# A change to a kernel

A Trainium2 kernel in raw Bass. Each change is traced through the code before it is run; then its result is given, and at the end why.

## The inputs

From the reference program:

~~~python
D_MODEL = 1024
BATCH = 1
SEQ = 512
DEPTH = 2
D_FF = 2816
MLSTM_HEADS = 4
MLSTM_HEAD_DIM = 64
MLSTM_WIDTH = MLSTM_HEADS * MLSTM_HEAD_DIM
MLSTM_CHUNK = 64
SSM_HEADS = 8
SSM_HEAD_DIM = 64
SSM_WIDTH = SSM_HEADS * SSM_HEAD_DIM
SSM_STATE = 128
SSM_GROUPS = 2
SSM_CONV = 4
SSM_CONV_DIM = SSM_WIDTH + 2 * SSM_GROUPS * SSM_STATE
SSM_CHUNK = 128
DIFF_HEADS = 4
DIFF_QK_DIM = 32
DIFF_V_DIM = 64
DIFF_WIDTH = DIFF_HEADS * DIFF_V_DIM
Q_BLOCK = 128
REL_BUCKETS = 32
REL_MAX_DIST = 128
D_MIX = MLSTM_WIDTH + SSM_WIDTH + DIFF_WIDTH
IN_SPLIT_SIZES = (MLSTM_WIDTH, MLSTM_WIDTH, MLSTM_WIDTH, MLSTM_WIDTH, MLSTM_HEADS, MLSTM_HEADS,
                  SSM_WIDTH, SSM_CONV_DIM, SSM_HEADS,
                  2 * DIFF_HEADS * DIFF_QK_DIM, 2 * DIFF_HEADS * DIFF_QK_DIM, DIFF_WIDTH)
D_IN = sum(IN_SPLIT_SIZES)
NORM_EPS = 1e-6
DEPTH_2 = 1
GRID_W = 64
CTX_LEN = 256
MIX_WIDTH = D_MODEL
DN_WIDTH = MIX_WIDTH // 2
DN_HEADS = 4
DN_HEAD_DIM = DN_WIDTH // DN_HEADS
def setup_inputs(seed=0):
    out = dict(first_inputs(seed))
    for name, value in second_inputs(seed + 1).items():
        if name != "x":
            out[name + "_2"] = value
    return out
def setup_inputs(seed=0):
    import zlib
    import numpy as np
    out = dict(_drawn_inputs(seed))
    spreads = {}
    factors = {'ssm_conv_b': 5.277,
     'ctx_2': 6.973,
     'c_ctx_2': 8.0,
     'b_mod_2': 8.0,
     'norm1_2': 8.0,
     'norm2_2': 8.0,
     'a_log_2': 3.73,
     'dn_norm_2': 8.0,
     'pool_scale_2': 4.297,
     'norm_f_2': 2.827}
    for name, (base, spread) in spreads.items():
        noise = np.random.default_rng([zlib.crc32(name.encode()), seed]).standard_normal(out[name].shape)
        drawn = base * np.exp(spread * noise) if base else spread * noise
        out[name] = __import__('jax').numpy.asarray(drawn.astype(out[name].dtype))
    for name, factor in factors.items():
        out[name] = (out[name] * factor).astype(out[name].dtype)
    return out
~~~

## The kernel

This version passes the check below. Parts that the changes do not touch are left out, as marked.

~~~python
import numpy as np
import concourse.bass as bass
import concourse.mybir as mybir
from concourse.alu_op_type import AluOpType as ALU
F32 = mybir.dt.float32
FR = mybir.dt.float32r
U32 = mybir.dt.uint32
ACT = mybir.ActivationFunctionType
AX = mybir.AxisListType.X
T = 512
D = 1024
FF = 2816
# ... lines 13 to 17 left out
SLOT = 2048
CONSTS = ["ident", "one", "b32", "GT", "LE", "LT", "GE", "NEGU", "bd"]
def const_arrays():
# ... lines 21 to 33 left out
    nf = np.maximum(n, 1).astype(np.float32)
# ... lines 35 to 59 left out
    out, at = {}, 0
# ... lines 61 to 67 left out
    def tick(self, key, by=1):
        self.n += by
        assert self.value.setdefault(key, self.n) == self.n, key
        return self.sem, by
    def at(self, key):
        return self.sem, (self.value.get(key, 1) if self.k.counting else self.value[key])
# ... lines 74 to 76 left out
    def tick(self, key, by=1):
        return self.count.tick((self.name, key), by)
    def at(self, key):
        return self.count.at((self.name, key))
# ... lines 81 to 83 left out
    def wait_ge(self, *points):
        for sem, v in points:
            if self.seen.get(sem.name, 0) < v:
                self.seen[sem.name] = v
                self.h.wait_ge(sem, v)
# ... lines 89 to 91 left out
class Ring:
    def __init__(self, k, name, slots, before=None):
        self.slots, self.count, self.released = slots, 0, {}
        self.landed = [k.count(f"{name}{i}") for i in range(len(slots))]
        self.before = before or {}
    def reserve(self, m):
        self.count += m
        return self.count - m
    def load(self, e, n, src, w=SLOT):
# ... lines 101 to 108 left out
    def at(self, n):
        return self.landed[n % len(self.slots)].at(n)
    def slot(self, n, w=SLOT):
# ... lines 112 to 114 left out
def mm3(e, out, l, r, start, stop):
    mm(e, out, l[0], r[0], start, False)
    mm(e, out, l[0], r[1], False, False)
    return mm(e, out, l[1], r[0], False, stop)
def tt(e, out, a, b, op):
    return e.h.tensor_tensor(out, a, b, op)
# ... lines 121 to 124 left out
def stt(e, out, a, s, b, op0, op1):
    return e.h.scalar_tensor_tensor(out, a, s, b, op0, op1)
def act(e, out, a, f, bias=0.0, scale=1.0, acc=None):
    if acc is not None:
        return e.h.activation(out, a, f, bias=bias, scale=scale, accum_out=acc)
    return e.h.activation(out, a, f, bias=bias, scale=scale)
def v3(ap, a):
    return ap.rearrange("p (a b) -> p a b", a=a)
def v4(ap, a, b):
    return ap.rearrange("p (a b c) -> p a b c", a=a, b=b)
class Space:
    def __init__(self, *regions):
        self.regions, self.used = regions, [0] * len(regions)
    def get(self, n):
        n = (n + 7) // 8 * 8
        for i, r in enumerate(self.regions):
            if self.used[i] + n <= r.shape[1]:
                self.used[i] += n
                return r[:, self.used[i] - n:self.used[i]]
        raise MemoryError(n)
# ... lines 145 to 151 stand in the diff
        al = self.al
        self.ring = Ring(self, "w_landed", [al(SLOT) for _ in range(NSLOT)])
        self.kst = al(128 * len(CONSTS))
        self.K = {n: self.kst[:, i * 128:(i + 1) * 128] for i, n in enumerate(CONSTS)}
        self.CO = {n: i * 128 for i, n in enumerate(CONSTS)}
# ... lines 157 to 161 left out
        self.xT = v3(al(4096), 8)
        self.hTf = al(4096)
        self.hT = v3(self.hTf, 8)
        self.rstd = al(512)
# ... lines 166 to 170 left out
        self.two = [al(512), al(512)]
# ... lines 172 to 185 left out
    def at(self, a, n, dt=F32):
        h = self.nc.alloc_sbuf_tensor_at(f"b{self.nbuf}", [128, n], dt, offset=MEM_AT + 4 * a)
        self.nbuf += 1
        self.where[h.name] = a
        return h[:, :]
    def al(self, n):
        a = self.top
        self.top += (n + 7) // 8 * 8
        assert self.top <= self.NM, (self.top, self.NM)
        return self.at(a, n)
    def reset(self, to=None):
        self.top = self.base if to is None else to
    def fr(self, ap):
        return self.at(self.where[ap.tensor.name] + ap.offset, ap.shape[1], FR)
    def parts(self, hi, lo, n=512):
        h, l = v3(self.fr(hi), 8), v3(self.fr(lo), 8)
        return lambda k: (h[:, k, 0:n], l[:, k, 0:n])
    def col(self, n, i=0, w=1):
        return self.cols[:, self.coff[n][0] + i:self.coff[n][0] + i + w]
# ... lines 205 to 209 left out
class Stage:
    def __init__(self, k, kind, name):
        self.k, self.name = k, name
        self.P, self.S, self.V, self.G = (Part(k.count(f"{kind}_{n}"), name) for n in ("sums", "acts", "vecs", "pools"))
        self.ends = []
    def enter(self, e):
        for c, key in self.before.ends:
            e.wait_ge(c.at(key))
# ... lines 218 to 221 left out
class Item:
# ... lines 223 to 228 stand in the diff
        self.ulo = [fr(region[:, 2048 * i + 1024:2048 * i + 2048]) for i in range(3)]
    def add(self, kind, src, w, tag, nf=8):
# ... lines 231 to 250 stand in the diff
        it = self.items[i]
        return self.P.at(("sum", i + 1 if it.kind == "tok" and it.half == 0 else i))
# ... lines 253 to 260 stand in the diff
        e.wait_ge(self.S.at(("hi", i)))
        tt(e, lo, src, hi.bitcast(F32), ALU.subtract).then_inc(*self.V.tick(("lo", i)))
        if self.items[i].half:
            self.k.ring.released[self.items[i].n] = [(self.V, ("lo", i))]
    def fm_pe(self, e, i, bank, n, src, ready, order=range(8)):
        hi, lo, _ = self.views(i)
        e.wait_ge(self.V.at(("lo", i)))
        for k in order:
            e.wait_ge(ready(k))
            t = mm3(e, bank[:, 0:n], (hi[:, k, :], lo[:, k, :]), src(k), k == order[0], k == order[-1])
        t.then_inc(*self.P.tick(("sum", i)))
    def tok_pe(self, e, i, bank, src, ready):
        half = self.items[i].half
        w = [self.views(j) for j in (i - half, i - half + 1)]
        e.wait_ge(self.V.at(("lo", i - half + 1)))
        for t in (2 * half, 2 * half + 1):
            c = slice(t * 128, t * 128 + 128)
            for k in range(8):
                hi, lo, _ = w[k // 4]
# ... lines 280 to 283 left out
        p.then_inc(*self.P.tick(("sum", i)))
    def stat_act(self, e, k, src, there):
        n = src.shape[1]
        out = self.k.two[k % 2] if k else self.k.nacc
        e.wait_ge(there)
        if k > 2:
            e.wait_ge(self.V.at(("add", k - 2)))
        act(e, out[:, 0:n], src, ACT.Square).then_inc(*self.S.tick(("sq", k)))
    def stat_dve(self, e, k, src):
# ... lines 293 to 296 left out
        tt(e, acc, acc, self.k.two[k % 2][:, 0:src.shape[1]], ALU.add).then_inc(*self.V.tick(("add", k)))
    def norm_pe(self, e, bank, n, there):
        e.wait_ge(there)
        mm(e, bank[:, 0:n], self.k.K["one"], self.k.nacc[:, 0:n]).then_inc(*self.P.tick("norm"))
# ... lines 301 to 308 left out
    def scale_act(self, e, n, dst, full=None):
        r = self.k.rstd[:, 0:n]
        e.wait_ge(self.V.at("recip"))
        act(e, r, r, ACT.Sqrt).then_inc(*self.S.tick("rstd"))
        for k in range(8):
            e.wait_ge(self.V.at(("scaled", k)))
            e.h.copy(dst(k)[0], self.norm_tmp(k, n, full)).then_inc(*self.S.tick(("nhi", k)))
    def scale_dve(self, e, n, src, dst, scale_col, shift_col=None, full=None):
        r = self.k.rstd[:, 0:n]
        e.wait_ge(self.S.at("rstd"))
        for k in range(9):
            if k < 8:
                tmp = self.norm_tmp(k, n, full)
                if k > 1:
                    e.wait_ge(self.V.at(("h", k - 2)))
                t = stt(e, tmp, src[:, k, :], scale_col(k), r, ALU.mult, ALU.mult)
                if shift_col is not None:
                    t.then_inc(*self.V.tick(("unshifted", k)))
                    e.wait_ge(self.V.at(("unshifted", k)))
                    t = ts(e, tmp, tmp, shift_col(k), ALU.add)
                t.then_inc(*self.V.tick(("scaled", k)))
            if k:
                j = k - 1
                e.wait_ge(self.S.at(("nhi", j)))
                tt(e, dst(j)[1], self.norm_tmp(j, n, full), dst(j)[0].bitcast(F32), ALU.subtract).then_inc(
                    *self.V.tick(("h", j)))
    def small_pe(self, e, bank, w, n, src):
        hi, lo = (v3(x[:, 128 * w:128 * w + 128], 8) for x in (self.k.swh, self.k.swl))
# ... lines 337 to 351 left out
class Modulation(Stage):
# ... lines 353 to 365 left out
    def bank(self, j):
        return self.k.bank[1 + j % 7]
# ... lines 368 to 416 left out
    def act(self, e):
        k, A, nc = self.k, self.k.A, self.k.nc
        e.h.dma_start(k.cols, A["cols"]).then_inc(*self.dma["cols"].tick(0, 16))
        e.h.dma_start(k.kst, A["k_const"]).then_inc(*self.dma["k_const"].tick(0, 16))
        e.h.dma_start(k.sel[0:4, :], A["k_sel"]).then_inc(*self.dma["k_sel"].tick(0, 16))
        e.h.dma_start(k.rows, A["rows"]).then_inc(*self.dma["rows"].tick(0, 16))
        e.h.dma_start(self.smw, A["smallw"]).then_inc(*self.dma["smallw"].tick(0, 16))
        e.wait_ge(self.dma["cols"].at(0))
        act(e, self.tmp, k.col("c", 0, 16), ACT.Tanh, scale=0.5).then_inc(*self.S.tick("tanh"))
        self.consts(e)
        e.h.dma_start(self.xt0, A["x"].rearrange("(t p) d -> p t d", p=128)).then_inc(*self.dma["x"].tick(0, 16))
        e.h.copy(k.swh, self.smw).then_inc(*self.S.tick("swh"))
        self.evict(e, 1)
        yield
# ... lines 431 to 444 left out
        for dst, at, c, n in ((k.A1, 8, 0, "norm1"), (k.A2, 32, 0, "norm2"), (k.Ac, 8, 1, "norm1")):
# ... lines 446 to 453 left out
        self.raw, self.cn, self.ctmp, self.tile0, self.dst, self.scale = raw, n, tmp, tile0, dst, scale
# ... lines 455 to 477 left out
        act(e, y, x, ACT.Tanh, scale=0.5).then_inc(*self.S.tick(("ctanh", i)))
# ... lines 479 to 499 left out
class Delta(Stage):
    def __init__(self, k, name, nt, kT, Kt, Vt, qT, ab, O, inputs, al=None):
        super().__init__(k, "delta", name)
        al = al or k.al
        self.nt, self.kT, self.Kt, self.Vt, self.qT, self.ab, self.O, self.inputs = nt, kT, Kt, Vt, qT, ab, O, inputs
        w8 = lambda: v3(al(8 * nt), nt)
        self.a, self.beta, self.x, self.e_, self.u, self.d = (w8() for _ in range(6))
        self.nb, self.eg, self.bg, self.tail, self.etot = (w8() for _ in range(5))
# ... lines 508 to 527 left out
    def pe(self, e):
        k, P, S, V, G, K, J = self.k, self.P, self.S, self.V, self.G, self.k.K, self.J
        B, nt, n8 = k.bank, self.nt, 8 * self.nt
# ... lines 531 to 540 left out
        for s in range(nt):
# ... lines 542 to 565 left out
            for lev in range(6):
                for j in J:
# ... lines 568 to 571 left out
                    else:
                        hi = 256 if lev == 0 else 384
# ... lines 574 to 583 left out
            for j in J:
                lo, hi = self.half(j)
# ... lines 586 to 609 left out
    def act(self, e):
        k, P, S, V, G = self.k, self.P, self.S, self.V, self.G
        nt, n8, B = self.nt, 8 * self.nt, k.bank
# ... lines 613 to 616 left out
        act(e, self.e_, self.d, ACT.Exp, scale=-1.0).then_inc(*S.tick("exp"))
# ... lines 618 to 624 left out
        act(e, self.e_, self.e_, ACT.Exp, scale=-1.0).then_inc(*S.tick("bexp"))
# ... lines 626 to 632 left out
        for s in range(nt):
# ... lines 634 to 656 left out
            for j in self.J:
                lo = self.half(j)[0]
# ... lines 659 to 669 left out
    def dve(self, e):
        k, P, S, V, G, K = self.k, self.P, self.S, self.V, self.G, self.k.K
        nt, B = self.nt, k.bank
# ... lines 673 to 702 left out
        for s in range(nt):
# ... lines 704 to 745 left out
            for j in self.J:
                e.wait_ge(P.at((s, j, "state")))
                st = k.ctxS[:, j, :]
                stt(e, st, st, self.sc(self.etot, s, j), B[j][:, 0:128], ALU.mult, ALU.add).then_inc(
                    *V.tick((s, j, "state")))
                if self.qT is not None:
                    o = self.O[:, self.tile(s, j), (j % 4) * 128:(j % 4) * 128 + 128]
                    stt(e, o, B[j][:, 128:256], self.sc(self.eg, s, j), o, ALU.mult, ALU.add).then_inc(
# ... lines 754 to 758 left out
        k, S, V, G = self.k, self.S, self.V, self.G
# ... lines 760 to 773 left out
class Context(Conv):
    def __init__(self, k):
        super().__init__(k, "ctx", "ctx")
        al = k.al
# ... lines 778 to 784 left out
        self.hp = k.parts(k.hTf, k.low, 256)
# ... lines 786 to 788 left out
                       lambda i: self.kT[:, i, :] if i < 4 else self.vT[:, i - 4, :], lambda i: 1.0 if i < 4 else None)
# ... lines 790 to 795 stand in the diff
        for i in range(8):
            self.load_sp(e, i)
        yield
    def bank(self, i):
        return self.k.bank[2 + i % 4]
    def turn(self, m):
        t = m % 2
        src, dst = (self.kT, self.Kt) if m < 2 else (self.vT, self.Vt)
# ... lines 804 to 807 left out
        k, P, S, V = self.k, self.P, self.S, self.V
# ... lines 809 to 834 left out
    def act(self, e):
        k, P, S, V = self.k, self.P, self.S, self.V
        self.enter(e)
        e.h.dma_start(self.ct, k.A["ctx"].rearrange("(t p) d -> p t d", p=128)).then_inc(*self.dma.tick(0, 16))
        for c in range(8):
            if c % 2:
                e.wait_ge(P.at(("fm", c)))
                e.h.copy(self.cT[:, c, :], k.bank[c % 7][:, 0:256]).then_inc(*S.tick(("fm", c)))
            self.stat_act(e, c, self.cT[:, c, :], self.fm_there(c))
        self.scale_act(e, 256, self.hp)
        self.split_act(e, 0)
        self.split_act(e, 1)
        for i in range(8):
            if i + 2 < 8:
                self.split_act(e, i + 2)
            self.put_act(e, i, self.bank(i), P.at(("sum", i)))
            if 0 < i <= 4:
                self.finish_act(e, i - 1)
            self.conv_act(e, i)
        for m in (1, 3):
            e.wait_ge(P.at(("turn", m)))
            e.h.copy(self.turn(m)[1], k.bank[m][:, :]).then_inc(*S.tick(("turn", m)))
        yield
    def dve(self, e):
        k, P, S, V = self.k, self.P, self.S, self.V
# ... lines 860 to 883 left out
class Start(Stage):
    stat_act, stat_dve = Dense.stat_act, Dense.stat_dve
# ... lines 886 to 902 left out
    def act(self, e):
        k, A = self.k, self.k.A
        self.enter(e)
        e.h.dma_start(self.oh[0:32, :], A["k_oh"]).then_inc(*self.dma["k_oh"].tick(0, 16))
        e.h.dma_start(self.rb[0:32, :], A["rel_bias"]).then_inc(*self.dma["rel_bias"].tick(0, 16))
# ... lines 908 to 913 stand in the diff
        self.enter(e)
        for m, (h, c0, n) in enumerate(self.pieces()):
            e.wait_ge(self.P.at(("F", m)), self.dma["k_neg"].at(0))
            tt(e, self.F[:, h, c0:c0 + n], k.bank[m][:, 0:n], self.neg[:, c0:c0 + n], ALU.add).then_inc(
# ... lines 918 to 924 stand in the diff
        e.wait_ge(self.V.at(("F", 7)))
        e.h.dma_start(k.Fd.ap().rearrange("h p x -> p h x"), self.F).then_inc(*self.dma["F_out"].tick(0, 16))
        e.wait_ge(self.dma["F_out"].at(0))
        src = bass.AP(tensor=k.Fd, offset=127, ap=[[639, 128], [128 * 640, 4], [1, 512]])
# ... lines 929 to 1001 stand in the diff
        k, P, S, V = self.k, self.P, self.S, self.V
        self.enter(e)
        for name, i in self.steps():
# ... lines 1005 to 1026 stand in the diff
        self.enter(e)
        for name, i in self.steps():
# ... lines 1029 to 1053 stand in the diff
    EARLY, LATE = (0, 1, 6), (7, 2, 3, 4, 5)
    def __init__(self, k, l):
        super().__init__(k, "mix", f"mix{l}")
        al = k.al
        k.reset()
        self.l, self.nt = l, 4
# ... lines 1060 to 1087 left out
        self.hp = k.parts(k.hTf, k.low)
        self.order = self.EARLY + self.LATE
        fr = lambda a: [(k.fr(a[:, i:i + 512]), k.fr(a[:, i + 512:i + 1024])) for i in range(0, a.shape[1] - 1023, 1024)]
        self.opp = dict(zip(self.order, fr(dq) + fr(x) + fr(y[:, 0:1024])))
        self.items = []
# ... lines 1093 to 1099 left out
        for i, (kind, blk) in enumerate((("z", 10), ("z", 11), ("mo", 9))):
            self.add("fm", win[2 + i], SLOT, ("xbc", i))
            self.add("tok", win[blk], SLOT, (kind, i % 2))
        self.add("fm", win[5], SLOT, ("xbc", 3))
        self.np = len(self.items)
# ... lines 1105 to 1125 stand in the diff
            elif i == 1:
                yield "gates", 0
# ... lines 1128 to 1173 left out
                yield "turn", 7
# ... lines 1175 to 1182 stand in the diff
        n = 2 * blk + half
# ... lines 1184 to 1191 left out
    def bank(self, i):
        if i >= self.np:
            return 4 + (i - self.np) % 4
        return 4 + self.nth(i) % 2
# ... lines 1196 to 1210 left out
        k, P, S, V, K, B = self.k, self.P, self.S, self.V, self.k.K, self.k.bank
# ... lines 1212 to 1334 left out
        k, P, S, V, B = self.k, self.P, self.S, self.V, self.k.bank
# ... lines 1336 to 1365 left out
    def diff_act(self, e, n):
        P, S, V, B = self.P, self.S, self.V, self.k.bank
# ... lines 1368 to 1372 left out
        if 2 <= n < 18:
# ... lines 1374 to 1376 left out
            e.h.copy(self.Lg[u % 3][1][:, 0:w], B[6][:, 0:w]).then_inc(*S.tick(("AT", u)))
# ... lines 1378 to 1383 left out
    def diff_dve(self, e, n):
        P, S, V, B = self.P, self.S, self.V, self.k.bank
        if 1 <= n < 17:
# ... lines 1387 to 1395 left out
            stt(e, L[0][:, 0:w], L[0][:, 0:w], m[:, 6:7], L[1][:, 0:w], ALU.mult, ALU.subtract).then_inc(*V.tick(("Aw", u)))
# ... lines 1397 to 1412 left out
    def act(self, e):
        k, P, S, V, B = self.k, self.P, self.S, self.V, self.k.bank
        self.enter(e)
# ... lines 1416 to 1421 stand in the diff
                it = self.items[i]
                if it.kind == "fm":
                    if it.tag[0] == "xbc":
                        e.wait_ge(V.at("xzero"))
                    e.wait_ge(P.at(("sum", i)))
                    e.h.copy(self.put(i), B[self.bank(i)][:, :]).then_inc(*S.tick(("put", i, 0)))
# ... lines 1428 to 1430 left out
                    elif it.tag[0] == "dqk":
# ... lines 1432 to 1434 left out
                        act(e, k.two[0], self.dqk[:, n, :], ACT.Square).then_inc(*S.tick(("dsq", n)))
                else:
                    e.wait_ge(P.at(("sum", i)))
                    b = B[it.half][:, :]
                    src = v4(b, 2, 4) if it.tag[0] == "V1" else v3(b, 2)
                    e.h.copy(self.put(i), src).then_inc(*S.tick(("put", i, 0)))
                    if it.tag[0] == "mo" and it.half:
                        mof = self.mo.rearrange("p a b -> p (a b)")
                        e.wait_ge(S.at(("put", i, 0)))
# ... lines 1444 to 1449 stand in the diff
                act(e, self.d1, self.SPx, ACT.Abs).then_inc(*S.tick("gabs"))
                e.wait_ge(S.at("gabs"))
                act(e, self.e1, self.d1, ACT.Exp, scale=-1.0).then_inc(*S.tick("gexp"))
# ... lines 1453 to 1455 left out
            elif name == "mt":
                e.wait_ge(V.at("mt"))
                act(e, self.em, self.mt, ACT.Exp, scale=-1.0).then_inc(*S.tick("em"))
# ... lines 1459 to 1481 left out
            elif name == "dsum":
                e.wait_ge(V.at(("drec", i)))
                act(e, k.two[1], k.two[1], ACT.Sqrt).then_inc(*S.tick(("drs", i)))
            elif name == "diff":
                self.diff_act(e, i)
            elif name == "xs":
                self.silu_act(e, 7)
                e.wait_ge(P.at(("sum", self.np - 1)))
# ... lines 1490 to 1504 left out
            elif name == "sA":
                h, x = i, i % 2
                if h % 4 == 0:
                    for s in (1, 3):
# ... lines 1509 to 1511 left out
                        e.h.copy(self.CB[:, s, s * 128:512], B[s][:, s * 128:512]).then_inc(*S.tick(("CB", h // 4, s)))
# ... lines 1513 to 1529 left out
            elif name == "snorm" and i == 4:
                e.wait_ge(V.at("srec"))
                act(e, self.sms, self.sms, ACT.Sqrt).then_inc(*S.tick("srs"))
            elif name == "turn":
                e.wait_ge(P.at(("turn", i)))
                e.h.copy(self.op(i)[0], B[self.turn_bank(i)][:, :]).then_inc(*S.tick(("yhi", i)))
            yield
    def silu_act(self, e, n):
        e.wait_ge(self.V.at(("conv", n, 3)))
        act(e, self.xbc[:, n, 3:515], self.cvt[n % 2], ACT.Tanh, scale=0.5).then_inc(*self.S.tick(("ctanh", n)))
# ... lines 1540 to 1543 left out
    def dve(self, e):
        k, P, S, V, K, B = self.k, self.P, self.S, self.V, self.k.K, self.k.bank
        self.enter(e)
        for name, i in self.steps():
            if name == "zero":
                e.h.memset(self.V1[:, :, :, 64:65], 1.0).then_inc(*V.tick("ones"))
            elif name == "xzero":
                e.wait_ge(P.at(("pv", 3)))
# ... lines 1552 to 1557 stand in the diff
            elif name == "sum" and i < self.np:
# ... lines 1559 to 1565 left out
            elif name == "sum":
                c = i - self.np
# ... lines 1568 to 1573 stand in the diff
            elif name in ("gates", "cum", "crow", "mt"):
# ... lines 1575 to 1687 left out
        V, S, l = self.V, self.S, self.l
# ... lines 1689 to 1696 left out
            e.h.tensor_reduce(ms, sq, AX, ALU.add).then_inc(*V.tick((which, "sum")))
# ... lines 1698 to 1715 left out
        k, S, V = self.k, self.S, self.V
# ... lines 1717 to 1729 left out
        S, V = self.S, self.V
# ... lines 1731 to 1735 left out
    def gate_dve(self, e, name):
        k, P, S, V, B = self.k, self.P, self.S, self.V, self.k.bank
# ... lines 1738 to 1774 left out
        elif name == "mt":
# ... lines 1776 to 1783 left out
            tt(e, lam[:, 4:5], lam[:, 2:3], lam[:, 3:4], ALU.subtract).then_inc(*V.tick("lamdiff"))
            e.wait_ge(V.at("lamdiff"))
            ts(e, lam[:, 5:6], lam[:, 4:5], self.lam_init, ALU.add).then_inc(*V.tick("lam"))
class Mixer2(Conv):
    def __init__(self, k):
        super().__init__(k, "mixb", "mixb")
        al = k.al
        k.reset()
        self.nt = 4
        self.qkf = al(4096)
        self.qT, self.kT = v3(self.qkf[:, 0:2048], 4), v3(self.qkf[:, 2048:4096], 4)
        self.gate, self.ab = v3(al(2048), 4), v3(al(64), 4)
# ... lines 1796 to 1803 left out
        self.hp = k.parts(k.hTf, k.low)
# ... lines 1805 to 1808 left out
        self.items = []
        w = k.A["win2"]
# ... lines 1811 to 1816 stand in the diff
    def sp(self, e):
        for i in range(len(self.items)):
            self.load_sp(e, i)
        for g in range(4):
# ... lines 1821 to 1828 stand in the diff
            if i + 2 < len(self.items):
                yield "split", i + 2
            yield "sum", i
            if pend is not None:
# ... lines 1833 to 1847 left out
        it = self.items[i]
        return 2 * it.tag[1] + it.half
    def tok_to(self, i):
        kind, blk, half = self.items[i].tag
# ... lines 1852 to 1855 left out
        src, dst = (self.kT, self.Kt) if m < 4 else (self.vT, self.Vt)
        return [src[:, i, t * 128:t * 128 + 128] for i in range(4)], dst[:, t, :]
    def pe(self, e):
        k, P, S, V, B = self.k, self.P, self.S, self.V, self.k.bank
# ... lines 1860 to 1913 left out
        k, P, S, V, B = self.k, self.P, self.S, self.V, self.k.bank
# ... lines 1915 to 1945 left out
    def dve(self, e):
        k, P, S, V, B = self.k, self.P, self.S, self.V, self.k.bank
        self.enter(e)
        e.h.memset(self.raw, 0.0).then_inc(*V.tick("zero"))
        for name, i in self.steps():
# ... lines 1951 to 1959 left out
            elif name == "gate":
# ... lines 1961 to 1964 left out
                tt(e, g, g, t, ALU.mult).then_inc(*V.tick(("gate", i)))
# ... lines 1966 to 1971 left out
            elif name == "box":
                e.wait_ge(P.at(("pool", i)))
                ts(e, self.poolT[:, i, :], B[2 * (i % 2) + 1][:, :], k.col("psc", i), ALU.mult).then_inc(*V.tick(("pool", i)))
# ... lines 1975 to 1978 left out
class MixerOut(Dense):
    def __init__(self, k, m):
        super().__init__(k, "outb", "outb")
        self.m, self.nt = m, 4
        self.sq, self.ms = k.hTf[:, 0:2048], k.al(16)
        self.op = k.parts(k.hTf, m.qkf)
        self.units()
# ... lines 1986 to 1991 stand in the diff
            self.load_sp(e, i)
# ... lines 1993 to 1996 left out
        k, P, S, V, B = self.k, self.P, self.S, self.V, self.k.bank
# ... lines 1998 to 2008 left out
    def act(self, e):
        k, P, S, V, B = self.k, self.P, self.S, self.V, self.k.bank
        self.enter(e)
        for c in range(16):
            act(e, self.sq[:, 128 * c:128 * c + 128], self.piece(c), ACT.Square, acc=self.ms[:, c:c + 1]).then_inc(
                *S.tick(("ssq", c)))
        e.wait_ge(V.at("recip"))
        act(e, self.ms, self.ms, ACT.Sqrt).then_inc(*S.tick("rstd"))
        self.split_act(e, 0)
        e.wait_ge(S.at(("ssq", 15)))
        for c in range(4):
            e.wait_ge(P.at(("turn", c)))
            e.h.copy(self.op(c)[0], B[c][:, :]).then_inc(*S.tick(("yhi", c)))
        for c in range(4):
            e.h.copy(self.op(4 + c)[0], self.m.poolT[:, c, :]).then_inc(*S.tick(("yhi", 4 + c)))
        self.split_act(e, 1)
        for i in range(8):
            if i + 2 < 8:
                self.split_act(e, i + 2)
            self.stat_act(e, i, k.xT[:, i, :], V.at(("x", i)))
        yield
    def dve(self, e):
        k, P, S, V, B, ms = self.k, self.P, self.S, self.V, self.k.bank, self.ms
# ... lines 2032 to 2060 left out
        al = k.al
# ... lines 2062 to 2064 left out
        self.hp = k.parts(hh, hl)
# ... lines 2066 to 2077 left out
        self.idx, self.ixT = k.memu[:, 0:64], k.memu[:, 64:72]
# ... lines 2079 to 2085 left out
        self.ring = Ring(k, "e_landed", self.slots)
# ... lines 2087 to 2096 left out
        self.ring.before[9] = self.ring.before[10] = [(self.P, ("ht", 7))]
# ... lines 2098 to 2129 left out
        k, P, S, V = self.k, self.P, self.S, self.V
# ... lines 2131 to 2140 left out
        k, P, S, V, B = self.k, self.P, self.S, self.V, self.k.bank
# ... lines 2142 to 2185 left out
        k, P, S, V, B = self.k, self.P, self.S, self.V, self.k.bank
# ... lines 2187 to 2228 left out
        P, V = self.P, self.V
# ... lines 2230 to 2233 left out
        e.h.tensor_copy(self.xeT[pr % 2][:, 0:4, :], v3(self.k.bank[6][:, :], 4)).then_inc(*V.tick(("xT", pr, 0)))
# ... lines 2235 to 2243 left out
        k, P, S, V, B, lg, mx = self.k, self.P, self.S, self.V, self.k.bank, self.lg, self.mx
# ... lines 2245 to 2255 left out
        e.h.tensor_reduce(mx[:, :, 0], lg, AX, ALU.add).then_inc(*V.tick("sum"))
# ... lines 2257 to 2299 left out
        k, P, V, G = self.k, self.P, self.V, self.G
# ... lines 2301 to 2312 left out
class Output(Dense):
# ... lines 2314 to 2323 left out
        k, P, S, V, B = self.k, self.P, self.S, self.V, self.k.bank
# ... lines 2325 to 2335 left out
    def act(self, e):
        k, P, S, V, B = self.k, self.P, self.S, self.V, self.k.bank
        r = k.rstd
        self.enter(e)
        e.wait_ge(V.at("recip"))
        act(e, r, r, ACT.Sqrt).then_inc(*S.tick("rstd"))
        for i in range(4):
            e.wait_ge(P.at(("ot", 2 * i + 1)))
            e.h.copy(self.ot[i][:, 512:1024], B[(2 * i + 1) % 6][:, :]).then_inc(*S.tick(("ot", 2 * i + 1)))
            e.wait_ge(V.at(("ot", 2 * i)), S.at(("ot", 2 * i + 1)))
            e.h.dma_start(k.out_x[i * 128:(i + 1) * 128, :], self.ot[i]).then_inc(*self.dma[i].tick(0, 16))
        yield
    def dve(self, e):
        k, P, S, V, B = self.k, self.P, self.S, self.V, self.k.bank
        self.enter(e)
        self.norm_dve(e, B[7], 512)
        e.wait_ge(S.at("rstd"))
        for c in range(8):
            stt(e, k.hT[:, c, :], k.xT[:, c, :], k.col("normf", c), k.rstd, ALU.mult, ALU.mult).then_inc(
# ... lines 2355 to 2359 left out
def build(nc, A, out_x):
# ... lines 2361 to 2367 left out
    for l in range(2):
        stages.append(FFN(k, 2 * l, f"n1_{l}"))
        stages.append(Mixer(k, l))
        stages[-1].bias_in = start.dma["bias"]
        stages.append(FFN(k, 2 * l + 1, f"n2_{l}"))
    m = Mixer2(k)
    space = Space(m.utf, m.rawf, k.units)
    stages += [m, Delta(k, "mixd", 4, m.kT, m.Kt, m.Vt, m.qT, m.ab, m.O, [], space.get), MixerOut(k, m), Experts(k, m), Output(k)]
# ... lines 2376 to 2381 stand in the diff
            for _ in s.sp(e) or ():
# ... lines 2383 to 2414 left out
def lay_out(i):
    f = lambda a: np.asarray(a)
    o = {}
    def blocks(w, nk, nc_):
        K_, N = w.shape
        a = w.reshape(K_ // (128 * nk), nk, 128, N // nc_, nc_).transpose(3, 0, 2, 1, 4)
        return a.reshape(-1, 128, nk * nc_)
# ... lines 2422 to 2429 stand in the diff
    o["win"] = np.stack([blocks(fm[l], 8, 256) for l in range(2)])
    o["wout"] = np.stack([blocks(f(i["w_out"])[l], 8, 256) for l in range(2)])
    w2 = f(i["w_in_2"])[0]
    o["win2"] = blocks(np.concatenate([w2[:, 0:1536], w2[:, 1552:2576]], 1), 8, 256)
    o["wout2"] = blocks(f(i["w_out_2"])[0], 8, 256)[None]
    o["wmod"] = blocks(f(i["w_mod_2"])[0], 4, 512)
# ... lines 2436 to 2477 left out
def kernel(**inputs):
# ... lines 2479 to 2482 left out
    A = {n[3:]: nc.dram_tensor(n, a.shape, mybir.dt.from_np(a.dtype), kind="ExternalInput").ap()
# ... lines 2484 to 2488 left out
~~~

## The check

Each version is built for the chip and then run in the instruction-level simulator with its race detector on. The run must end, and the outputs must be finite and agree with the reference within bounds. A version can fail by a data race, a semaphore race, a deadlock, NaN or inf, wrong values, a read of memory that it has not written, or a refusal by the build. The simulator fills memory that was never written with NaN and refuses most reads of bytes that still belong to an earlier tile. The race detector takes semaphore waits and drains, with what follows from them, as order. Queue order serves between TensorE's matmuls and transposes, except in the row-tile case below; on another engine it does not order a compute instruction's write after an earlier compute instruction's read, whatever the distance. It also counts as data races, when nothing orders them, two engines on one PSUM bank and 32-partition quadrant, reads included; two matmuls from different row tiles of one tiling mode into one bank and quadrant; and two Pool instructions in which different Q7 cores both read or both write the same 16 partitions, the cores being counted from each operand's start partition. A wait on an engine's compute instruction covers its earlier compute instructions. Most reads of SBUF or PSUM bytes last written under another tensor's name are refused, padding included.

## Change 1, to the kernel above

~~~diff
--- before.py
+++ after.py
@@ -145,7 +145,7 @@
 class Kernel:
     def __init__(self, nc, A, out_x):
         self.nc, self.A, self.out_x, self.counting = nc, A, out_x, True
-        self.counts, self.top, self.where, self.nbuf = {}, 0, {}, 0
+        self.counts, self.top, self.where, self.nbuf, self.unit_log = {}, 0, {}, 0, []
         self.NM = 53000
         self.memu = nc.alloc_sbuf_tensor_at("memu", [128, 192], U32, offset=MEM_AT + 4 * self.NM)
         self.bank = [nc.alloc_psum_tensor(f"ps{i}", [128, 512], F32) for i in range(8)]
@@ -223,6 +223,7 @@
     def __init__(self, kind, n, half, src, tag, nf=8):
         self.kind, self.n, self.half, self.src, self.tag, self.nf = kind, n, half, src, tag, nf
 class Dense(Stage):
+    after, presplit = None, False
     def units(self):
         fr, region = self.k.fr, self.k.units
         self.uhi = [fr(region[:, 2048 * i:2048 * i + 1024]) for i in range(3)]
@@ -231,20 +232,33 @@
         n = self.k.ring.reserve(1)
         for half in range(2):
             self.items.append(Item(kind, n, half, (src, w), (*tag, half), nf))
+    def number(self):
+        log = self.k.unit_log
+        self.g0 = len(log)
+        log += [(self, i) for i in range(len(self.items))]
+    def ahead(self, i):
+        j = i + 2
+        if j < len(self.items):
+            yield "split", j
+        elif self.after is not None:
+            yield "nsplit", j - len(self.items)
+    def first(self):
+        if not self.presplit:
+            yield "split", 0
+            yield "split", 1
     def load_sp(self, e, i):
         it = self.items[i]
         if it.half == 0:
             self.k.ring.load(e, it.n, *it.src)
     def views(self, i):
-        it, u = self.items[i], i % len(self.uhi)
+        it, u = self.items[i], (self.g0 + i) % 3
         slot = self.k.ring.slot(it.n, it.src[1])
         if it.kind == "fm":
             m, src = 8, v3(slot, 8)[:, :, it.half * 128:it.half * 128 + 128]
         elif it.kind == "tok":
             m, src = 4, v3(slot, 8)[:, 4 * it.half:4 * it.half + 4, :]
         else:
-            m = it.nf // 2
-            src = v3(slot, it.nf)[:, it.half * m:it.half * m + m, :]
+            m, src = it.nf, v3(slot, 2 * it.nf)[:, it.half * it.nf:it.half * it.nf + it.nf, :]
         n = m * 128 if it.kind == "down" else 1024
         return v3(self.uhi[u][:, 0:n], m), v3(self.ulo[u][:, 0:n], m), src
     def summed(self, i):
@@ -253,8 +267,9 @@
     def split_act(self, e, i):
         hi, lo, src = self.views(i)
         e.wait_ge(self.k.ring.at(self.items[i].n))
-        if i >= len(self.uhi):
-            e.wait_ge(self.summed(i - len(self.uhi)))
+        if self.g0 + i >= 3:
+            stage, j = self.k.unit_log[self.g0 + i - 3]
+            e.wait_ge(stage.summed(j))
         e.h.copy(hi, src).then_inc(*self.S.tick(("hi", i)))
     def split_dve(self, e, i):
         hi, lo, src = self.views(i)
@@ -790,6 +805,7 @@
         self.items, self.nt = [], 2
         for blk in range(4):
             self.add("fm", k.A["win2"][2 + blk], SLOT, (blk,))
+        self.number()
         self.dma = k.count("in_ctx")
         self.ends = [(self.V, "S0"), (self.S, ("turn", 3)), (self.P, ("turn", 3))]
     def sp(self, e):
@@ -908,6 +924,9 @@
         e.h.dma_start(self.neg, A["k_neg"]).then_inc(*self.dma["k_neg"].tick(0, 16))
         for c in range(8):
             self.stat_act(e, c, k.xT[:, c, :], self.S.at(("sq", 0)) if c else self.before.V.at((self.before.nt - 1, 7, "state")))
+            self.after.pre_act(e, c)
+        for i in range(2):
+            self.after.split_act(e, i)
         yield
     def dve(self, e):
         k = self.k
@@ -918,7 +937,12 @@
                 *self.V.tick(("F", m)))
         for c in range(8):
             self.stat_dve(e, c, k.xT[:, c, :])
-        yield
+            self.after.pre_dve(e, c)
+        for i in range(2):
+            self.after.split_dve(e, i)
+        yield
+    def x_there(self, c):
+        return self.before.V.at((self.before.nt - 1, 7, "state"))
     def pool(self, e):
         k = self.k
         self.enter(e)
@@ -929,73 +953,82 @@
         e.h.dma_start(k.bias4, src).then_inc(*self.dma["bias"].tick(0, 16))
         yield
 class FFN(Dense):
+    GROUPS = (6, 6, 6, 4)
     def __init__(self, k, idx, nm):
         super().__init__(k, "ffn", f"ffn{idx}")
         al = k.al
         k.reset()
         self.nm = nm
         self.hp = k.parts(k.hTf, k.low)
-        self.ahi, self.alo = v3(k.fr(al(12 * 512)), 12), v3(k.fr(al(12 * 512)), 12)
+        self.ahi, self.alo = v3(k.fr(al(6 * 512)), 6), v3(k.fr(al(6 * 512)), 6)
+        self.g = [al(512), al(512)]
         self.units()
         self.items, self.nt = [], 4
-        f0 = 0
-        for grp, nf in enumerate((12, 10)):
-            for f in range(f0, f0 + nf, 2):
+        self.f0 = [0, 6, 12, 18]
+        for grp, nf in enumerate(self.GROUPS):
+            for f in range(self.f0[grp], self.f0[grp] + nf, 2):
                 g, u = k.ring.reserve(1), k.ring.reserve(1)
                 for h in range(2):
                     self.items.append(Item("fm", g, h, (k.A["wg"][idx, f // 2], SLOT), ("gate", f + h)))
                     self.items.append(Item("fm", u, h, (k.A["wu"][idx, f // 2], SLOT), ("up", f + h)))
-            f0 += nf
-            for d in range(8):
-                self.add("down", k.A["wd%d" % grp][idx, d], nf * 128, ("down", grp, d), nf)
+            for d in range(0, 8, 2):
+                n = k.ring.reserve(1)
+                for h in range(2):
+                    self.items.append(Item("down", n, h, (k.A["wd%d" % grp][idx, d // 2], nf * 256), ("down", grp, d + h), nf))
         self.index = {it.tag: i for i, it in enumerate(self.items)}
+        self.number()
         self.ends = [(self.V, ("add", 7)), (self.P, ("sum", len(self.items) - 1))]
     def sp(self, e):
         for i in range(len(self.items)):
             self.load_sp(e, i)
         yield
-    def place(self, i):
+    def bank(self, i):
+        return self.k.bank[i % 4]
+    def read(self, i):
         tag = self.items[i].tag
-        if tag[0] != "down":
-            return 2 * tag[1] - (0 if tag[0] == "gate" else -1) + (8 if tag[1] >= 12 else 0)
-        return 24 + tag[2] + (28 if tag[1] else 0)
-    def place_free(self, p):
-        if p < 24 or 32 <= p < 52:
-            q = p if p < 24 else p - 8
-            return self.V.at(("both" if q % 2 else "silu", q // 2))
-        return self.V.at(("x", 0, p - 24) if p < 32 else ("x", 1, p - 52))
+        return self.V.at(tag if tag[0] == "down" else ({"gate": "g", "up": "both"}[tag[0]], tag[1]))
+    def group(self, f):
+        return min(f // 6, 3)
     def steps(self):
-        n = len(self.items)
-        for i in range(2):
-            yield "split", i
-        yield "norm", 0
-        for i in range(n):
-            if i + 2 < n:
-                yield "split", i + 2
+        yield from self.first()
+        for i in range(len(self.items)):
+            yield from self.ahead(i)
             yield "sum", i
+            if i == 0:
+                yield "norm", 0
+    def pre_act(self, e, k):
+        e.wait_ge(self.before.x_there(k))
+        act(e, self.hp(k)[0], self.k.xT[:, k, :], ACT.Copy, scale=self.k.col(self.nm, k)).then_inc(*self.S.tick(("nhi", k)))
+    def pre_dve(self, e, k):
+        e.wait_ge(self.S.at(("nhi", k)))
+        hi, lo = self.hp(k)
+        stt(e, lo, self.k.xT[:, k, :], self.k.col(self.nm, k), hi.bitcast(F32), ALU.mult, ALU.subtract).then_inc(
+            *self.V.tick(("h", k)))
+    def x_there(self, d):
+        return self.V.at(("down", 3, d))
     def pe(self, e):
         k, P, S, V = self.k, self.P, self.S, self.V
-        self.enter(e)
+        if self.idx0:
+            self.enter(e)
         for name, i in self.steps():
-            it = self.items[i]
             if name == "norm":
                 self.norm_pe(e, k.bank[7], 512, self.before.V.at(("add", 7)))
             elif name == "sum":
-                p = self.place(i)
-                bank = k.bank[p % 7]
-                if p >= 7 and (it.tag[0] != "down" or it.half == 0):
-                    e.wait_ge(self.place_free(p - 7))
+                it = self.items[i]
+                if i >= 4:
+                    e.wait_ge(self.read(i - 4))
+                elif self.before.name[:3] == "ffn":
+                    e.wait_ge(self.before.read(len(self.before.items) - 4 + i))
                 if it.tag[0] != "down":
-                    self.fm_pe(e, i, bank, 512, self.hp, lambda c: V.at(("h", c)))
+                    self.fm_pe(e, i, self.bank(i), 512, self.hp, lambda c: V.at(("h", c)))
                 else:
-                    grp, m = it.tag[1], it.nf // 2
+                    grp = it.tag[1]
                     hi, lo, _ = self.views(i)
                     e.wait_ge(V.at(("lo", i)))
-                    for j in range(m):
-                        f = it.half * m + j
-                        e.wait_ge(V.at(("alo", f + 12 * grp)))
-                        t = mm3(e, bank[:, :], (hi[:, j, :], lo[:, j, :]), (self.ahi[:, f, :], self.alo[:, f, :]),
-                                f == 0, f == it.nf - 1)
+                    for j in range(it.nf):
+                        e.wait_ge(V.at(("alo", self.f0[grp] + j)))
+                        t = mm3(e, self.bank(i)[:, :], (hi[:, j, :], lo[:, j, :]), (self.ahi[:, j, :], self.alo[:, j, :]),
+                                j == 0, j == it.nf - 1)
                     t.then_inc(*P.tick(("sum", i)))
             yield
     def act(self, e):
@@ -1005,22 +1038,28 @@
             tag = self.items[i].tag
             if name == "split":
                 self.split_act(e, i)
+            elif name == "nsplit":
+                self.after.split_act(e, i)
             elif name == "norm":
-                self.scale_act(e, 512, self.hp)
+                e.wait_ge(V.at("recip"))
+                act(e, k.rstd, k.rstd, ACT.Sqrt).then_inc(*S.tick("rstd"))
             elif tag[0] == "up":
                 f = tag[1]
-                fi, t = f % 12, k.two[f % 2]
-                e.wait_ge(P.at(("sum", self.index["gate", f])))
+                grp = self.group(f)
+                t, g = k.two[f % 2], self.g[f % 2]
+                e.wait_ge(V.at(("g", f)))
                 if f >= 2:
                     e.wait_ge(V.at(("alo", f - 2)))
-                act(e, t, k.bank[self.place(self.index["gate", f]) % 7][:, :], ACT.Tanh, scale=0.5).then_inc(
-                    *S.tick(("tanh", f)))
+                act(e, t, g, ACT.Tanh, scale=0.5).then_inc(*S.tick(("tanh", f)))
                 e.wait_ge(V.at(("both", f)))
-                if f >= 12:
-                    e.wait_ge(P.at(("sum", self.index["down", 0, 7, 1])))
-                e.h.copy(self.ahi[:, fi, :], t).then_inc(*S.tick(("ahi", f)))
-            elif tag[0] == "down" and tag[1:2] == (1,) and tag[3]:
-                self.stat_act(e, tag[2], k.xT[:, tag[2], :], V.at(("x", 1, tag[2])))
+                if grp:
+                    e.wait_ge(P.at(("sum", self.index["down", grp - 1, 7])))
+                e.h.copy(self.ahi[:, f - self.f0[grp], :], t).then_inc(*S.tick(("ahi", f)))
+            elif tag[0] == "down" and tag[1] == 3:
+                d = tag[2]
+                if self.pre_next:
+                    self.after.pre_act(e, d)
+                self.stat_act(e, d, k.xT[:, d, :], V.at(tag))
             yield
     def dve(self, e):
         k, P, S, V = self.k, self.P, self.S, self.V
@@ -1029,25 +1068,35 @@
             tag = self.items[i].tag
             if name == "split":
                 self.split_dve(e, i)
+            elif name == "nsplit":
+                self.after.split_dve(e, i)
             elif name == "norm":
                 self.norm_dve(e, k.bank[7], 512)
-                self.scale_dve(e, 512, k.xT, self.hp, lambda c: k.col(self.nm, c))
+            elif tag[0] == "gate":
+                f = tag[1]
+                e.wait_ge(P.at(("sum", i)), S.at("rstd"))
+                if f >= 2:
+                    e.wait_ge(V.at(("silu", f - 2)))
+                tt(e, self.g[f % 2], self.bank(i)[:, :], k.rstd, ALU.mult).then_inc(*V.tick(("g", f)))
             elif tag[0] == "up":
                 f = tag[1]
-                fi, t = f % 12, k.two[f % 2]
-                bg, bu = (k.bank[self.place(self.index[q, f]) % 7] for q in ("gate", "up"))
+                fi, t, g = f - self.f0[self.group(f)], k.two[f % 2], self.g[f % 2]
                 e.wait_ge(S.at(("tanh", f)))
-                stt(e, t, t, 1.0, bg[:, :], ALU.add, ALU.mult).then_inc(*V.tick(("silu", f)))
-                e.wait_ge(V.at(("silu", f)), P.at(("sum", i)))
-                tt(e, t, t, bu[:, :], ALU.mult).then_inc(*V.tick(("both", f)))
+                stt(e, t, t, 1.0, g, ALU.add, ALU.mult).then_inc(*V.tick(("silu", f)))
+                e.wait_ge(V.at(("silu", f)))
+                tt(e, t, t, k.rstd, ALU.mult).then_inc(*V.tick(("scaled", f)))
+                e.wait_ge(V.at(("scaled", f)), P.at(("sum", i)))
+                tt(e, t, t, self.bank(i)[:, :], ALU.mult).then_inc(*V.tick(("both", f)))
                 e.wait_ge(S.at(("ahi", f)))
                 tt(e, self.alo[:, fi, :], t, self.ahi[:, fi, :].bitcast(F32), ALU.subtract).then_inc(*V.tick(("alo", f)))
-            elif tag[0] == "down" and tag[3]:
-                grp, d = tag[1:3]
+            elif tag[0] == "down":
+                grp, d = tag[1:]
                 e.wait_ge(P.at(("sum", i)))
                 x = k.xT[:, d, :]
-                stt(e, x, k.bank[self.place(i) % 7][:, :], 0.25, x, ALU.mult, ALU.add).then_inc(*V.tick(("x", grp, d)))
-                if grp:
+                stt(e, x, self.bank(i)[:, :], 0.25, x, ALU.mult, ALU.add).then_inc(*V.tick(tag))
+                if grp == 3:
+                    if self.pre_next:
+                        self.after.pre_dve(e, d)
                     self.stat_dve(e, d, x)
             yield
 class Mixer(Dense):
@@ -1105,21 +1154,23 @@
         self.last_tok = max(i for i, it in enumerate(self.items) if it.kind == "tok")
         for blk in range(4):
             self.add("fm", k.A["wout"][l, blk], SLOT, ("out", blk))
+        self.number()
         self.ends = [(self.V, ("add", 7)), (self.P, ("sum", len(self.items) - 1))]
     def op(self, c):
         return self.opp[c]
+    def x_there(self, c):
+        return self.V.at(("x", c))
     def sp(self, e):
         for i in range(len(self.items)):
             self.load_sp(e, i)
         yield
     def steps(self):
         yield "zero", 0
-        yield "split", 0
-        yield "split", 1
+        yield from self.first()
         yield "norm", 0
         diff = 0
         for i in range(self.np):
-            yield "split", i + 2
+            yield from self.ahead(i)
             yield "sum", i
             if i == 0:
                 yield "small", 0
@@ -1175,8 +1226,7 @@
         for c in (2, 3, 4, 5):
             yield "turn", c
         for i in range(self.np, len(self.items)):
-            if i + 2 < len(self.items):
-                yield "split", i + 2
+            yield from self.ahead(i)
             yield "sum", i
     def put(self, i):
         kind, blk, half = self.items[i].tag
@@ -1416,6 +1466,8 @@
         for name, i in self.steps():
             if name == "split":
                 self.split_act(e, i)
+            elif name == "nsplit":
+                self.after.split_act(e, i)
             elif name == "norm":
                 self.scale_act(e, 512, self.hp)
             elif name == "sum" and i < self.np:
@@ -1444,6 +1496,7 @@
                         act(e, mof, mof, ACT.Tanh, scale=0.5).then_inc(*S.tick("motanh"))
             elif name == "sum":
                 c = i - self.np
+                self.after.pre_act(e, c)
                 self.stat_act(e, c, k.xT[:, c, :], V.at(("x", c)))
             elif name == "gates":
                 e.wait_ge(V.at("SPx"))
@@ -1552,6 +1605,8 @@
                 e.h.memset(self.xbc[:, :, 0:3], 0.0).then_inc(*V.tick("xzero"))
             elif name == "split":
                 self.split_dve(e, i)
+            elif name == "nsplit":
+                self.after.split_dve(e, i)
             elif name == "norm":
                 self.norm_dve(e, B[7], 512)
                 self.scale_dve(e, 512, k.xT, self.hp, lambda c: k.col(f"nm_{self.l}", c))
@@ -1568,6 +1623,7 @@
                 e.wait_ge(P.at(("sum", i)))
                 x = k.xT[:, c, :]
                 tt(e, x, B[self.bank(i)][:, :], x, ALU.add).then_inc(*V.tick(("x", c)))
+                self.after.pre_dve(e, c)
                 self.stat_dve(e, c, x)
             elif name == "small":
                 self.small_dve(e, B[6], 512)
@@ -1811,6 +1867,7 @@
         for blk, kind in ((0, "fm"), (1, "fm"), (6, "gate"), (2, "fm"), (3, "fm"), (7, "gate"), (4, "fm"), (5, "fm"),
                           (8, "ut"), (9, "ut")):
             self.add("fm" if kind == "fm" else "tok", w[blk], SLOT, (kind, blk))
+        self.number()
         self.last_gate = max(i for i, it in enumerate(self.items) if it.tag[0] == "gate")
         self.nbox = k.ring.reserve(4)
         self.ends = [(self.V, "O"), (self.S, ("mT", 3)), (self.P, ("pool", 3))]
@@ -1821,8 +1878,7 @@
             self.k.ring.load(e, self.nbox + g, self.k.A["k_box"][g])
         yield
     def steps(self):
-        yield "split", 0
-        yield "split", 1
+        yield from self.first()
         yield "norm", 0
         pend = None
         for i, it in enumerate(self.items):
@@ -1986,6 +2042,7 @@
         self.items = []
         for blk in range(4):
             self.add("fm", k.A["wout2"][0, blk], SLOT, ("out", blk))
+        self.number()
         self.ends = [(self.V, ("add", 7)), (self.P, ("sum", 7))]
     def sp(self, e):
         for i in range(len(self.items)):
@@ -2376,6 +2433,12 @@
     stages[-2].delta = stages[-4]
     for a, b in zip(stages, stages[1:]):
         b.before = a
+        if a.name[:3] in ("sta", "ffn", "mix") and b.name[:3] in ("ffn", "mix") and a.name != "mixb":
+            a.after, b.presplit = b, True
+        if b.name[:3] == "ffn":
+            b.idx0 = a.name == "start"
+        if a.name[:3] == "ffn":
+            a.pre_next = b.name[:3] == "ffn"
     def sync(h):
         e = Eng(h)
         for s in stages:
@@ -2422,8 +2485,10 @@
     pairs = [("ffn1", 0), ("ffn2", 0), ("ffn1", 1), ("ffn2", 1)]
     o["wg"] = np.stack([blocks(f(i[n + "_w_gate"])[l], 8, 256) for n, l in pairs])
     o["wu"] = np.stack([blocks(f(i[n + "_w_up"])[l], 8, 256) for n, l in pairs])
-    o["wd0"] = np.stack([blocks(f(i[n + "_w_down"])[l, 0:1536], 12, 128) for n, l in pairs])
-    o["wd1"] = np.stack([blocks(f(i[n + "_w_down"])[l, 1536:], 10, 128) for n, l in pairs])
+    two = lambda a: a.reshape(4, 2, 128, -1).transpose(0, 2, 1, 3).reshape(4, 128, -1)
+    for g in range(4):
+        o["wd%d" % g] = np.stack([two(blocks(f(i[n + "_w_down"])[l, 768 * g:768 * g + 768], 6 if g < 3 else 4, 128))
+                                  for n, l in pairs])
     w = f(i["w_in"])
     fm = np.concatenate([w[:, :, 0:512], w[:, :, 1544:2568], w[:, :, 2576:3088], w[:, :, 512:1024],
                          w[:, :, 1032:1544], w[:, :, 3088:3344]], 2)
~~~

### Trace

1. The hunks, in the diff's order.
- `Kernel`: adds the Python list `unit_log`.
- `Dense`: adds `after`, `presplit`, `number`, `ahead`, `first`. `views` takes unit `(self.g0 + i) % 3`, and a "down" half becomes `nf` blocks of a slot of `2 * nf` blocks. `split_act` waits on the log's entry three back.
- `Context`, `Mixer`, `Mixer2`, `MixerOut`: call `number()`. The mixers use `first()`, and `Mixer` uses `ahead()` with "nsplit" branches.
- `Start`: calls `pre_act`, `pre_dve` and two splits of the next stage, and gains `x_there`.
- `FFN`: four groups (6, 6, 6, 4), `ahi`/`alo` of 6 blocks, two buffers `g`, banks `i % 4`, "norm" after sum 0, `rstd` applied after the matmuls, pre-work for the next FFN.
- `Mixer`: calls `pre_act`/`pre_dve` of the next FFN.
- `build`: sets `after`, `presplit`, `idx0`, `pre_next`.
- `lay_out`: `wd0` to `wd3`, two 128-column blocks per slot.

2. Shapes of the down weights. `blocks(w[768g:768g+768], 6, 128)` gives 8 × 128 × 768, and `two` pairs these to 4 × 128 × 1536. The load is `nf * 256` = 1536 columns, within SLOT = 2048. The last group covers rows 2304 to 2815, 512 rows, `nf` = 4, 1024 columns. In `views`, `v3(slot, 2 * nf)` has 12 blocks of 128, and half 1 takes blocks 6 to 11, which is the odd output block. The tag `("down", grp, d + h)` agrees. The shapes close.

3. Space in FFN. `ahi` and `alo` go from 12 × 512 to 6 × 512 words each, and `g` adds 1024 words, so the stage shrinks.

4. Do the splits land under the name that is read? `fr` makes a new handle on each call, so every stage has its own names for the unit bytes. The earlier stage calls `self.after.split_act` and `self.after.split_dve`, which go through the later stage's `views`, and the later stage's PE uses the same `views`. If Context is first in the log with 8 items, `ffn0` has `g0` = 8, its item 0 takes unit 2, and its wait is on Context's sum 5, the last user of unit 2. In a middle trip, item i waits for item i − 3 of the log, the same unit. The names and reuse agree.

5. Does the early write of `hp` overtake readers of `hT`? For FFN to FFN, `pre_act` waits `self.before.x_there(k)`, which is `V.at(("down", 3, d))`. That DVE instruction waited for the sum of a group 3 "down" item, and every gate and up matmul precedes it on PE. The Trainium skill's TensorE page says matmuls start and complete in program order, so the old `hT` is read by then. `pre_dve` waits for `nhi`, which itself followed the DVE's update of `x`, so the DVE's re-read of `xT` is ordered as well. This closes.

6. PSUM banks of the new FFN. Item i writes bank `i % 4` and first waits `self.read(i - 4)`, which is `g` for a gate, `both` for an up, or the down update. Each is the sole PSUM reader of that item, since tanh now reads `g` in SBUF. Across FFN stages the first four wait on the previous stage's last four. After a mixer, the out projections use banks 4 to 7. The readers of the mixer's banks 0 to 3 are partly in lines left out, so that boundary stays open. The norm's bank 7 write waits `before.V.at(("add", 7))`, after the last update of `x`.

7. The algebra. `g` = gate × rstd, then tanh(g/2), then (tanh + 1) × g, then × rstd, then × the up sum, with 0.25 at the residual as before. The tokens lie along the free dimension, as in the old `src × rstd`, so the scaling commutes with the matmul over features. The intended values are right.

8. The order of steps in FFN, run by hand for `ffn0`. `presplit` is True because `start` precedes it, so `first()` yields nothing. The loop at i = 0 gives `("split", 2)` from `ahead(0)`, then `("sum", 0)`, then `("norm", 0)`. At i = 1 it gives `("split", 3)`, `("sum", 1)`. Item 0 is `("gate", 0)` and item 1 is `("up", 0)`.

9. PE on those steps: sum 0 uses `hp`, which was prepared by `Start`, and the unit split there. It ticks `("sum", 0)`, then goes to the norm matmul into bank 7 behind `add 7`. Nothing in sum 0 needs `rstd`. PE gets through both.

10. DVE on the same steps: split 2 runs. Then `("sum", 0)` has tag "gate", and the branch emits `e.wait_ge(P.at(("sum", i)), S.at("rstd"))`. Only the following step, "norm", runs `self.norm_dve(e, k.bank[7], 512)`. Who raises `rstd`?

11. ACT on the same steps: split 2 ticks `("hi", 2)`. `("sum", 0)` with a gate tag matches no branch. "norm" emits `e.wait_ge(V.at("recip"))` and then the Sqrt, which ticks `"rstd"`. So `rstd` needs `recip`. Within FFN's DVE code only `norm_dve` can tick `"recip"`. Its body is left out, but every printed user (`scale_act`, here, `MixerOut`, `Output`) waits `recip` where the DVE side calls that method or its own equivalent, and no other FFN DVE line ticks it.

12. Could the wait on `rstd` be skipped or met early? `Eng.wait_ge` drops a wait only when `seen` already holds the value. The acts counter is in tick order: `nhi`, `hi 0`, `hi 1` in `Start`, then `hi 2`, then `rstd`. At that point DVE has waited for `hi 2` at most, one tick short of `rstd`. The wait is therefore emitted and asks for a value that only the Sqrt gives.

13. Could issue order rescue it? The wait stands in the DVE's own stream before the norm's instructions. The Trainium skill calls the VectorE queue strict FIFO, so `recip` cannot be issued past the blocked wait. DVE waits for ACT's `rstd`, ACT waits for DVE's `recip`, and `recip` sits behind the blocked wait. This is a cycle at the first gate of the first FFN, independent of timing.

14. Remaining places, briefly. The mixers keep "norm" before their first "sum", so they have no such cycle. `Output` is unchanged. The loads for presplit items follow on the sync stream, and `FFN.sp` and `Mixer.sp` have no `enter`, so the early splits do not wait on their own stage. The added tensor operands (a `[128, 1]` scale column on ScalarE, one PSUM input per VectorE instruction) are legal: `tt(g, bank, rstd)` has one PSUM input and the last `tt` has one.

15. Weighing. The unseen mixer bank boundary is only a possible fault and would be met after `ffn0`. The `rstd`/`recip` cycle is certain and met first, in `ffn0`, right after the first gate sum. The forecast is a hang with DVE waiting for `rstd` and ACT waiting for `recip`.

Verdict before the run: it deadlocks (chance of passing: 3 in 100).

### Result

The version deadlocked.

~~~text
DeadlockException: Deadlock detected!
simulate(): machine quiescent with 51 timeline(s) still parked — deadlock:
  core 0 I-11815: parked on SemWait { wait: SyncWait { sync_type: semaphore, id: 145, ant_name: Some("mixb_vecs"), wait_mode: sem_ge_imm, wait_value: Some(162), wait_reg: None }, receive_overhead_ns: 8 }
  core 0 I-13263: parked on SemWait { wait: SyncWait { sync_type: semaphore, id: 137, ant_name: Some("ffn_vecs"), wait_mode: sem_ge_imm, wait_value: Some(15), wait_reg: None }, receive_overhead_ns: 29 }
~~~

## Trying a fix

Steps 10 to 13 found it. On `ffn_vecs`, eight `h` and `lo` 0 to 2 reach 11; blocked `g` 0 is 12, so the wait for 15 lies beyond it. `mixb_vecs` 162 belongs to a stage never reached. DVE needs `norm_dve` before its first gate; PE's order can stay.

~~~diff
--- before.py
+++ after.py
@@ -1071,8 +1071,8 @@
             elif name == "nsplit":
                 self.after.split_dve(e, i)
-            elif name == "norm":
-                self.norm_dve(e, k.bank[7], 512)
-            elif tag[0] == "gate":
+            elif name == "sum" and tag[0] == "gate":
                 f = tag[1]
+                if i == 0:
+                    self.norm_dve(e, k.bank[7], 512)
                 e.wait_ge(P.at(("sum", i)), S.at("rstd"))
                 if f >= 2:
~~~

DVE now issues the norm work before it waits for `rstd`. PE reaches the norm matmul after sum 0 without needing `g`, and ACT then takes `recip` and raises `rstd`, so the cycle opens in every FFN. The "norm" step does nothing on DVE, and no tick is added or lost. The main risk is a race that the deadlock hid: early `pre_act` writes over `hTf` and `low`, or banks 0 to 3 after a mixer, which rest on left-out lines. Chance of passing: 73 in 100.

The patched version passed the check.

The pass confirms that the `rstd`/`recip` cycle was the fault, and the check reported no race at the `hTf`, `low` or bank boundaries that the forecast feared; the patched version was not run on a chip. The patch cures the fault. It gives up no overlap that the change wanted, since PE still runs sum 0 before the norm matmul. The mixers already yield "norm" before their first sum, so no other place needs mending.

## Why change 1 failed

The rule that decides is that an engine's wait must not stand in front of that engine's own part in producing the awaited value. It comes from the code's order of steps, with the Trainium skill's statement that the ScalarE and VectorE queues are strict FIFO. Before the change, `yield "norm", 0` stood ahead of the loop, so no gate came before it. A chip would hang too; not run.

The trace in hindsight. The forecast of a deadlock was right, by the right cause. Steps 10 to 13 decided it; step 12's recount holds, with eight `nhi` and `hi` 0 to 2 making 11 and `rstd` at 12. Step 11 rested on the left-out body of `norm_dve` for the tick of `recip`, and step 4 on Context being first in the log. Step 6's doubt about the mixer's banks 0 to 3 still rests on left-out lines, but the patched version passed with the race detector on, so the check found no fault there. On a chip that boundary is not run.

To carry over. When a change moves a wait or the work that leads to its value, as here where the scaling moved from before the matmuls to after them, list each engine's instructions for the first trip and check that each wait stands after that engine's own part, if it has one, in producing the awaited value.
